# A change to a kernel

A Trainium2 kernel in raw Bass. Each change is traced through the code before it is run; then its result is given, and at the end why.

## The inputs

From the reference program:

~~~python
D_MODEL = 1024
BATCH = 1
SEQ = 256
DEPTH = 1
GRID_W = 64
ATTN_HEADS = 8
HEAD_DIM = 64
ATTN_WIDTH = ATTN_HEADS * HEAD_DIM
WIN_ROWS = 8
WIN_COLS = 16
Q_COLS = 16
BAND_COLS = 2 * WIN_COLS
CONV_WIDTH = D_MODEL - ATTN_WIDTH
CONV_K = 31
IN_WIDTH = 3 * ATTN_WIDTH + 2 * CONV_WIDTH
N_EXPERTS = 16
EC_CAPACITY_FACTOR = 2
EXPERT_FF = 2048
NORM_EPS = 1e-6
CTX_LEN = 256
N_ADA = 6
DIFF_HEADS = 8
DIFF_DH = 64
Q_W = 2 * DIFF_HEADS * DIFF_DH
K_W = 2 * DIFF_HEADS * DIFF_DH
V_W = DIFF_HEADS * 2 * DIFF_DH
ATTN_OUT = V_W
Q_BLK = 128
ROPE_BASE = 10000.0
SGU_CHUNK = 128
SGU_GROUPS = 8
SGU_W = 1024
SGU_GROUP_W = SGU_W // SGU_GROUPS
Z_W = 2 * SGU_W
GATE_W = 2 * D_MODEL
IN_W = Q_W + K_W + V_W + Z_W + GATE_W
PEER_HEADS = 8
PEER_N_KEYS = 128
PEER_N_EXPERTS = PEER_N_KEYS * PEER_N_KEYS
PEER_TOPK = 16
PEER_PK_DIM = 128
PEER_Q_DIM = 2 * PEER_PK_DIM
PEER_BLK = 128
RMS_EPS = 1e-6
_drawn_inputs = setup_inputs
def setup_inputs(seed=0):
    out = dict(first_inputs(seed))
    for name, value in second_inputs(seed + 1).items():
        if name != "x":
            out[name + "_2"] = value
    return out
def setup_inputs(seed=0):
    import zlib
    import numpy as np
    out = dict(_drawn_inputs(seed))
    spreads = {}
    factors = {'rpb': 3.313,
     'conv_ln_g': 3.01,
     'conv_ln_b': 3.164,
     'attn_out_g': 3.298,
     'conv_out_g': 3.202,
     'norm2_g': 4.326,
     'g_pre_mix_2': 6.353,
     'g_post_mix_2': 7.188,
     'g_pre_ffn_2': 2.728,
     'g_post_ffn_2': 8.0,
     'b_gate_2': 8.0,
     'lambda_q1_2': 4.053,
     'lambda_k1_2': 2.784,
     'lambda_q2_2': 8.0,
     'lambda_k2_2': 8.0,
     'subln_g_2': 8.0,
     'sgu_ln_g_2': 8.0,
     'sgu_ln_b_2': 8.0,
     'sgu_b_2': 8.0}
    for name, (base, spread) in spreads.items():
        noise = np.random.default_rng([zlib.crc32(name.encode()), seed]).standard_normal(out[name].shape)
        drawn = base * np.exp(spread * noise) if base else spread * noise
        out[name] = __import__('jax').numpy.asarray(drawn.astype(out[name].dtype))
    for name, factor in factors.items():
        out[name] = (out[name] * factor).astype(out[name].dtype)
    return out
~~~

## The kernel

This version passes the check below. Parts that the changes do not touch are left out, as marked.

~~~python
import concourse.bass as bass
import concourse.mybir as mybir
import numpy as np
F32 = mybir.dt.float32
U32 = mybir.dt.uint32
ALU = mybir.AluOpType
ACT = mybir.ActivationFunctionType
AX = mybir.AxisListType.X
MULT, ADD, SUB, MAX, EQ = ALU.mult, ALU.add, ALU.subtract, ALU.max, ALU.is_equal
NS = 6
SLOT = 4096
NARENA = 25904
# ... lines 13 to 36 left out
    def hit(self, owner, kind, *key, also=(), by=1):
        assert self.owner.setdefault(kind, owner) == owner, kind
        self.n[kind] = self.n.get(kind, 0) + by
        for name in ((kind, *key), *also):
            if self.dry:
                assert name not in self.value, name
                self.value[name] = kind, self.n[kind]
            else:
                assert self.value[name] == (kind, self.n[kind]), name
        return self.sem(kind), by
# ... lines 47 to 49 left out
    def wait_ge(self, *event):
        if event and not self.ev.dry:
            kind, n = self.ev.value[event]
            if self.seen.get(kind, 0) < n:
                self.eng.wait_ge(self.ev.sem(kind), n)
                self.seen[kind] = n
    def hit(self, *event, also=(), by=1):
        return self.ev.hit(self.own, *event, also=also, by=by)
    def step(self, ins):
        self.n += 1
        ins.then_inc(self.ev.sem(self.own), 1)
    def wait_step(self):
        if self.seen.get(self.own, 0) < self.n:
            self.eng.wait_ge(self.ev.sem(self.own), self.n)
            self.seen[self.own] = self.n
# ... lines 65 to 72 left out
        self.of = {}
        self.start()
    def start(self):
        self.ids, self.n, self.last = list(range(8)), 0, {}
# ... lines 77 to 81 left out
        before = self.last.get(b, ())
        self.last[b] = group
        self.of[group] = b
        return b, before
    def at(self, *group):
        return self.of.get(group, 0)
def build(nc, D, out):
    from contextlib import ExitStack
    ctx = ExitStack()
    with ctx:
        PK = ctx.enter_context(nc.sbuf_tensor("PK", [128, NPACK], F32))
        AR = ctx.enter_context(nc.sbuf_tensor("AR", [128, NARENA + NS * SLOT], F32))
        PS = ctx.enter_context(nc.psum_tensor("PS", [128, 8, 512], F32))
        ev = Events(lambda name: ctx.enter_context(nc.semaphore(name)))
        banks = Banks()
# ... lines 97 to 99 left out
        def ar(off, *shape):
            n = 1
            for s in shape:
                n *= s
            t = AR[:, off:off + n]
            if len(shape) == 2:
                return t.rearrange("p (a b) -> p a b", a=shape[0])
            if len(shape) == 3:
                return t.rearrange("p (a b c) -> p a b c", a=shape[0], b=shape[1])
            return t
        ident, ones = pk("ident"), pk("ones")
# ... lines 111 to 116 left out
        X, XN, HT, MOD, SM = ar(0, 2, 1024), ar(2048, 2, 1024), ar(4096, 8, 256), ar(6144, 48, 2), ar(6240, 208)
# ... lines 118 to 123 left out
        ss1, ssc, ssa, ss2, lm, ss3, ss4 = small(2), small(2), small(2), small(2), small(4), small(2), small(2)
        COL = small(64).rearrange("p (q j) -> p q j", q=8)
        lam, ssx, smv, ss2b = small(4), small(2), small(8), small(1)
# ... lines 127 to 136 left out
        TMPR, MX, LS, BIAS = ar(o + 9472, 256), ar(o + 9728, 32), ar(o + 9760, 16), ar(o + 9776, 8, 512)
# ... lines 138 to 140 left out
        LATER, OH = ar(o, 8, 384), ar(o + 4096, 2, 512)
        FIRST = ar(NARENA - 1280, 8, 128)
        XS = [(FIRST if e < 4 else LATER)[:, :, 32 * (e % 4 if e < 4 else e - 4):][:, :, 0:32] for e in range(16)]
        PLACES = [o, o + 5120, 4096]
        SG, HID = ar(o + 6144, 512), ar(o + 6656, 512)
# ... lines 146 to 152 stand in the diff
        CR, BD, REP, msk = ar(o + 640, 512), ar(SPARE + 4096, 16, 32), ar(o + 1152, 2, 4, 32), ar(o + 1472, 2)
        HCT, CX = ar(o + 1536, 8, 256), ar(o + 3584, 2, 1024)
# ... lines 155 to 161 left out
        BB = BU
        o = W0 + 4096
# ... lines 164 to 170 stand in the diff
        G1, G2, OO, Y2 = ar(o + 10240, 1024), ar(W0, 1024), XN, [ar(o + 8192, 1024), ar(o + 5120, 1024)]
        work = [(a, h) for a in range(2) for h in range(8)]
        Q1 = o + 4096
        QP = [ar(o + 14336, 16, 128), ar(o, 16, 128)]
# ... lines 175 to 184 left out
        PAIRS = ["q", "k", "v", "z0", "z2", "ga", "gs"]
        QX2 = QX.rearrange("p a h t -> p a (h t)")
# ... lines 187 to 192 stand in the diff
        COUNT = {P6: 10, SA: 11, SB: 12, SA0: 6, SA1: 7, S50: 0, S51: 1}
        IN = {}
        def weight(name, n):
            return D[name][n].rearrange("p (j n) -> p j n", j=8)
        def mixer_order():
            todo = []
            def do(text):
# ... lines 200 to 216 stand in the diff
                if 1 <= s <= 8:
# ... lines 218 to 229 stand in the diff
                             + [("cmb", s - 1)] * (9 <= s < 17) + [("exp", s)] * (s < 16) + [("ao", s - 3)] * (s >= 11))
            def steps(*groups):
# ... lines 232 to 250 stand in the diff
                    90: [("back", 1)], 94: [("bke", 1), ("gain2",), ("gain2p",)], 99: [("gain2e",)]}
# ... lines 252 to 256 left out
            for n in range(257):
# ... lines 258 to 275 left out
                if n == 253:
                    todo.append(("part", 1))
            assert not late
# ... lines 279 to 288 stand in the diff
            for dc in range(4):
                pieces = [(m, n, q) for m, q in AHEAD[dc] for n in range(2)]
                total, done = len(pieces), 0
                for b in range(16):
# ... lines 293 to 299 stand in the diff
                        for x in news:
                            todo.append(("pre", pre, *x))
# ... lines 302 to 314 left out
            todo += [("bias",), ("spread", 3, 3), ("biasb",)]
            return todo
        PHASE = expert_order()
# ... lines 318 to 330 stand in the diff
                elif (stage, *x) == ("rt0", 8):
                    new = {o + 16384: ("used", "wq", 0, 1), o + 18432: ("used", "wq", 0, 1), W0 + 2048: ("used", "wq", 3, 0)}
                free.update(new)
# ... lines 334 to 340 left out
        def tensor(pe, w):
            banks.start()
            def turn(by, tag, src, strided, a, *after, second=None):
# ... lines 344 to 654 left out
            def down(dc, i, blk):
# ... lines 656 to 667 left out
                x.then_inc(*w.hit("mm", *key, also=[("used", *key)] + [("mm", "eo", dc, q)] * (blk == 3)))
            def spread(dc, i):
# ... lines 670 to 679 left out
                x.then_inc(*w.hit("mm", "spread", dc, i, also=[("mm", "y", dc)] * (i == 3)))
            def quarter_turn(dc):
                b, before = banks.use("half", dc)
                w.wait_ge(*before)
# ... lines 684 to 690 stand in the diff
                r = PAIRS.index(m)
                for a in range(2):
                    b, before = banks.use("part", m, n, q, a)
# ... lines 694 to 698 left out
                    if a == 0:
                        x.then_inc(*w.hit("mm", "part", m, n, q, a))
# ... lines 701 to 711 left out
                x.then_inc(*w.hit("mm", "part", m, n, q, 1, also=[("used", *key)] if n else ()))
            def bias_pairs():
# ... lines 714 to 717 left out
                pe.matmul(PS[:, b, :], PAIRSUM, BIASB, start=True, stop=True).then_inc(*w.hit("mm", "bias4"))
# ... lines 719 to 734 left out
            def norm_turn(a):
                for tag, j in (("turned", 6), ("moved", 7)):
                    b, before = banks.use(tag, "h3", a)
                    w.wait_ge(*before)
                    w.wait_ge("xn4", a)
                    pe.transpose(PS[:, b, 0:128], XN[:, a, j * 128:(j + 1) * 128], ident).then_inc(*w.hit("mm", tag, "h3", a))
                if a == 0:
                    keep_busy("turn", n=2)
            def rope(x, n, a):
# ... lines 744 to 755 stand in the diff
                for n in range(2):
                    b, before = to[n]
                    w.wait_ge(*before)
                    p = slice(32 * (2 * n + a), 32 * (2 * n + a) + 32)
                    pe.matmul(PS[:, b, :], same32[p, r:r + 1].broadcast_to([32, 128]), BIASB[p, :], start=True, stop=False)
                w.wait_ge("in", *key)
                for event in h2m[a]:
                    w.wait_ge(*event)
# ... lines 764 to 770 stand in the diff
                    w.wait_ge(*before)
                    w.wait_ge("zn", a)
# ... lines 773 to 775 left out
                    x.then_inc(*w.hit("mm", "zmix", a, q))
            def zturn(a):
                turn("copied", "sg", U[:, a, :], False, a, ("zmix", a, 1))
            def bs(n, a):
                tokens(("bs", n, a), ("w_bs", n, a), SGT[a], 0, [("copied", "sg", a, 1)], True)
            def att_scores(ix):
# ... lines 782 to 785 left out
                w.wait_ge("kq", "q", 1, a)
# ... lines 787 to 818 left out
            def ba(n, a):
# ... lines 820 to 909 left out
            mine = {"norm_turn": norm_turn, "rope": rope, "rest": rest, "bs": bs, "zmix": zmix,
# ... lines 911 to 916 left out
        def vector(v, w):
            def rstd1(tag, dst, src, n, eps, *after):
                for event in after:
                    w.wait_ge(*event)
                v.tensor_scalar(dst, src, 1.0 / n, eps, MULT, ADD).then_inc(*w.hit("mean", tag))
            def rstd2(tag, dst):
                w.wait_ge("root", tag)
                v.reciprocal(dst, dst).then_inc(*w.hit("rstd", tag))
# ... lines 925 to 987 left out
                        v.tensor_scalar(AT[:, a, h * 64:(h + 1) * 64], PS[:, banks.at("at", h, 1), a * 64:(a + 1) * 64],
                                        LS[:, 2 * h + a:2 * h + a + 1], None, MULT).then_inc(*w.hit("at", h, a))
# ... lines 990 to 1124 left out
                v.tensor_copy(COL[:, 7, :], MOD[:, 24:32, 0]).then_inc(*w.hit("col"))
# ... lines 1126 to 1160 left out
            w.wait_ge("in", "final_g")
# ... lines 1162 to 1167 left out
            def gathered(dc, i):
# ... lines 1169 to 1172 left out
                v.tensor_copy(EO[:, i % 2, :], PS[:, BH + i % 2, 0:256]).then_inc(*w.hit("eo", dc, QUADS[dc][i]))
# ... lines 1174 to 1176 left out
                v.tensor_tensor(x, x, PS[:, YB[2 + dc % 2], a * 256:(a + 1) * 256], ADD).then_inc(*w.hit("x2", dc, a))
            def gained(dc, a):
# ... lines 1179 to 1185 stand in the diff
                v.tensor_tensor(HT[:, 2 * dc:2 * dc + 2, :], PS[:, banks.at("half", dc), :].rearrange("p (j t) -> p j t", j=2),
                                COL[:, 0, 2 * dc:2 * dc + 2].unsqueeze(2).broadcast_to([128, 2, 256]), MULT).then_inc(*w.hit("half", dc))
# ... lines 1188 to 1194 stand in the diff
            def first_sums():
                for a in range(2):
                    w.wait_ge("sumsq", "x3", 2, a)
                    w.wait_ge("sumsq", "x4", 2, a)
# ... lines 1199 to 1204 left out
            def bias_sum():
                w.wait_ge("mm", "part", LAST_PART[0], 1, LAST_PART[1], 1)
                v.tensor_copy(BIASB, PS[:, BB, :]).then_inc(*w.hit("bsum"))
            def bias_block():
                w.wait_ge("mm", "bias4")
                w.wait_ge("in", "b_gate")
                v.tensor_tensor(BIASB, PS[:, banks.at("bias4"), :], BGT, ADD).then_inc(*w.hit("bsum", 4, also=[("bias4",), ("biasb",)]))
            def both_norms(a):
                s3, s4 = ss3[:, a:a + 1], ss4[:, a:a + 1]
                w.wait_ge("sumsq", "x3", 3, a)
                w.wait_ge("pre8", a)
                w.step(v.scalar_tensor_tensor(s8[:, a:a + 1], s3, 1e-6, s8a[:, a:a + 1], MULT, ADD))
                w.wait_ge("sumsq", "x4", 3, a)
                w.wait_step()
# ... lines 1219 to 1225 stand in the diff
                elif stage == "spread":
# ... lines 1227 to 1242 left out
            both_norms(0)
            gained(3, 1)
            def norm_turn(a):
                d = HT[:, 6, a * 128:(a + 1) * 128]
                w.wait_ge("mm", "turned", "h3", a)
                w.wait_ge("col")
                v.tensor_scalar(d, PS[:, banks.at("turned", "h3", a), 0:128], COL[:, 0, 6:7], COL[:, 5, 6:7], MULT, ADD).then_inc(
# ... lines 1250 to 1276 stand in the diff
                w4 = src.rearrange("p (h q i f) -> p h q i f", h=8, q=2, i=2)
                r4 = RT[:, r, :].rearrange("p (h q i f) -> p h q i f", h=8, q=2, i=2)
# ... lines 1279 to 1281 left out
                w.step(v.tensor_tensor(w4[:, :, :, 1, :], w4[:, :, :, 1, :], sb, MULT))
# ... lines 1283 to 1305 stand in the diff
                    w.wait_ge("mm", "zmix", a, q)
                    for g in range(4 * q, 4 * q + 4):
                        u = U[:, a, g * 128:(g + 1) * 128]
                        i = v.scalar_tensor_tensor(u, PS[:, banks.at("zmix", a, q), (g % 4) * 128:(g % 4 + 1) * 128],
                                                   pk("sgub")[:, g:g + 1], u, ADD, MULT)
                    i.then_inc(*w.hit("zmix", a, q))
            def bs(n, a):
                w.wait_ge("mm", "bs", n, a)
                w.wait_ge("z", "gs", n, a)
                v.tensor_tensor(Y[:, a, n * 512:(n + 1) * 512], TMPG[:, a, n * 512:(n + 1) * 512], PS[:, banks.at("bs", n, a), :],
                                MULT).then_inc(*w.hit("bs", n, a))
            def att_exp(ix):
# ... lines 1318 to 1320 left out
                    w.step(v.tensor_reduce(d[:, q:q + 1], PS[:, banks.at("exp", ix, q), :], AX, MAX))
                    w.wait_step()
                    v.tensor_scalar(d[:, 2 + q:3 + q], d[:, q:q + 1], -0.125, None, MULT).then_inc(*w.hit("dm", ix, q))
            def att_combine(ix):
                ls = LSUM[:, 2 * ix:2 * ix + 2]
                w.wait_ge("exp", ix, 1)
# ... lines 1327 to 1333 left out
                v.scalar_tensor_tensor(AA[:, ix % 2, :], PP[:, ix % 2, 0, :], ls[:, 0:1], TT, MULT, SUB).then_inc(*w.hit("cmb", ix))
            def row_of(tag, col):
                if tag == "g1":
                    w.wait_ge("mm", "bs", 1, 0)
# ... lines 1338 to 1361 left out
                v.tensor_tensor(o3, o3, SSO[:, a * 8:a * 8 + 8].unsqueeze(2).broadcast_to([128, 8, 128]), MULT).then_inc(*w.hit("on", a))
# ... lines 1363 to 1365 left out
            def bae(n, a):
# ... lines 1367 to 1370 left out
                v.tensor_tensor(g, g, PS[:, banks.at("ba", n, a), :], MULT).then_inc(*w.hit("ba", n, a))
# ... lines 1372 to 1374 left out
            def ope(n, a):
# ... lines 1376 to 1380 left out
            def up1(a):
# ... lines 1382 to 1386 left out
            def up2(a):
# ... lines 1388 to 1391 left out
            def fn1(a):
                rstd1(("x5", a), ss6[:, a:a + 1], ss6[:, a:a + 1], 1024, 1e-6, ("sumsq", "x5", a))
            def fn2(a):
# ... lines 1395 to 1465 left out
            def row(ix, k):
                a, h = work[ix]
                off, _ = ROWS[ix, k]
                rows = AR[:, off:off + 1024]
# ... lines 1470 to 1472 left out
            def rt5(ix):
# ... lines 1474 to 1484 left out
                if ix == 15:
                    for k in range(12, 16):
                        v.tensor_scalar(LAST[:, k - 12, :], ident, GT[:, ix, k:k + 1], None, MULT).then_inc(*w.hit("gated_row", k))
            def part(a):
                w.wait_ge("mm", "row", 8 * a + 7, 5 if a else 7)
                for g in (1, 3):
                    v.tensor_copy(PART[:, g, :], PS[:, ACC[a][g], :]).then_inc(*w.hit("part_b", a, g, also=[("part", a, g)]))
            def leave(a):
                w.wait_ge("row", "g2", 1)
                for m in range(2):
                    b = banks.at("leave", a, m)
                    w.wait_ge("sumsq", "out", a, m)
# ... lines 1497 to 1502 left out
                rstd2(("out", a), SMX[:, a, 2:3])
                w.wait_ge("rstd", ("out", a))
                for m in range(2):
# ... lines 1506 to 1512 stand in the diff
                    "norm_turn": norm_turn,
                    "fte": ffn_turn, "qse": query_mean, "rt1": rt1, "rt2": rt2, "rt3": rt3, "rt4": rt4, "row": row, "rt5": rt5, "part": part, "leave": leave}
# ... lines 1515 to 1517 left out
        def scalar(act, w):
            def root(tag, dst):
                w.wait_ge("mean", tag)
                act.activation(dst, dst, ACT.Sqrt).then_inc(*w.hit("root", tag))
            def row_square(tag, a, ss):
                act.activation(XN[:, a, :], X[:, a, :], ACT.Square, accum_out=ss).then_inc(*w.hit("sumsq", tag, a))
            def copied(tag, dst, a):
                for q in range(2):
                    w.wait_ge("mm", "copied", tag, a, q)
                    act.copy(dst[:, 4 * q:4 * q + 4, :], PS[:, banks.at("copied", tag, a, q), :].rearrange("p (j t) -> p j t", j=4)).then_inc(
# ... lines 1528 to 1541 left out
            def softmax(i):
                for h in (2 * i, 2 * i + 1):
                    w.wait_ge("mx", h)
                    for a in range(2):
                        act.activation(S1[:, h % 4, a, :], S1[:, h % 4, a, :], ACT.Exp, bias=MX[:, 16 + 2 * h + a:17 + 2 * h + a],
                                       accum_out=LS[:, 2 * h + a:2 * h + a + 1]).then_inc(*w.hit("soft", h, a))
# ... lines 1548 to 1628 left out
            def context_value(n, a):
                w.wait_ge("mm", "vc", n, a)
                act.copy(VC[:, a, n * 512:(n + 1) * 512], PS[:, banks.at("vc", n, a), :]).then_inc(*w.hit("vc", n, a))
            for e in range(16):
# ... lines 1633 to 1644 left out
                if e < 4:
                    j = 2 * e + 1
                    w.wait_ge("mm", "xsa", j)
                    act.activation(LATER[:, j, :], PS[:, banks.at("xsa", j), 0:384], ACT.Copy, scale=pk("g2")[:, j:j + 1]).then_inc(
                        *w.hit("xsa", j))
                w.wait_ge("mm", "hdt", e)
                act.copy(HDT[e].rearrange("p a b -> p (a b)"), PS[:, BH, :]).then_inc(*w.hit("hdt", e))
                if e == 1:
# ... lines 1653 to 1655 left out
                    for a in range(2):
                        act.activation(CX[:, a, :], IN["ctx",][:, a, :], ACT.Square, accum_out=ssx[:, a:a + 1]).then_inc(
                            *w.hit("sumsq", "cx", a))
                    root("cx", ssx)
            def squares(dc, a):
                f = slice(dc * 256, (dc + 1) * 256)
                s3 = ss3[:, a:a + 1] if dc == 3 else SQ3[:, a, dc:dc + 1]
                w.wait_ge("x2", dc, a)
                if dc + a:
                    w.wait_ge("sumsq", "x3", *((dc, 0) if a else (dc - 1, 1)))
                act.activation(JUNK[:, 0, :], X[:, a, f], ACT.Square, scale=1.0 / 32, accum_out=s3).then_inc(*w.hit("sumsq", "x3", dc, a))
            def gained_squares(dc, a):
                f = slice(dc * 256, (dc + 1) * 256)
                s4 = ss4[:, a:a + 1] if dc == 3 else SQ4[:, a, dc:dc + 1]
# ... lines 1670 to 1683 stand in the diff
                        squares(x[0], a)
                        gained_squares(x[0], a)
                elif stage == "piece":
# ... lines 1687 to 1698 left out
            def norm_turn(a):
                w.wait_ge("mm", "moved", "h3", a)
                act.activation(HT[:, 7, a * 128:(a + 1) * 128], PS[:, banks.at("moved", "h3", a), 0:128],
# ... lines 1702 to 1712 stand in the diff
                    if m == "z2":
                        i = act.activation(d, d, ACT.Gelu, accum_out=smv[:, 2 * a + n:2 * a + n + 1])
                    else:
                        i = act.activation(d, d, ACT.Gelu if m == "z0" else ACT.Sigmoid)
                    i.then_inc(*w.hit("z", m, n, a))
# ... lines 1718 to 1729 stand in the diff
            def att_exp(ix):
                for q in range(2):
# ... lines 1732 to 1734 left out
                    act.activation(PP[:, ix % 2, q, :], PS[:, banks.at("exp", ix, q), :], ACT.Exp, bias=DM[:, ix, 2 + q:3 + q], scale=0.125,
                                   accum_out=LSUM[:, 2 * ix + q:2 * ix + q + 1]).then_inc(*w.hit("exp", ix, q))
            def att_combine(ix):
                w.wait_ge("lsl", ix)
                w.wait_ge("exp", ix, 1)
                if ix:
                    w.wait_ge("cmb", ix - 1)
                act.activation(TT, PP[:, ix % 2, 1, :], ACT.Copy, scale=LSUM[:, 2 * ix + 1:2 * ix + 2]).then_inc(*w.hit("tt", ix))
            def att_turn(ix):
                w.wait_ge("mm", "att", ix)
                if ix > 1:
                    w.wait_ge("mm", "av", ix - 2)
                act.copy(ATT[:, ix % 2, :], PS[:, banks.at("att", ix), :]).then_inc(*w.hit("att", ix))
            def att_out(ix):
                a, h = work[ix]
# ... lines 1750 to 1753 left out
                act.activation(PS[:, b, 0:128], PS[:, b, 0:128], ACT.Square, accum_out=SSO[:, a * 8 + h:a * 8 + h + 1]).then_inc(
                    *w.hit("osq", ix))
            def ope(n, a):
                b = banks.at("y2sq", n, a)
                w.wait_ge("y2", n, a)
                act.activation(PS[:, b, :], PS[:, b, :], ACT.Square, accum_out=ssy[:, 2 * a + n:2 * a + n + 1]).then_inc(
                    *w.hit("y2sq", n, a))
            def up2(a):
# ... lines 1762 to 1765 left out
            def qm(h, a):
# ... lines 1767 to 1769 left out
                w.wait_ge("bs", 1, h // 4)
                act.copy(d, PS[:, banks.at("qp", h, a), 0:256].rearrange("p (q t) -> p q t", q=2)).then_inc(*w.hit("qp", h, a))
# ... lines 1772 to 1774 left out
                act.activation(SQP[:, i % 2, :].rearrange("p (q t) -> p q t", q=2), d, ACT.Square).then_inc(*w.hit("qsq", h, a))
            def rt4(ix):
                w.wait_ge("smx", ix)
                act.activation(GT[:, ix, :], BV[:, ix, :], ACT.Exp, bias=SMX[:, ix, 0:1], accum_out=SMX[:, ix, 1:2]).then_inc(
                    *w.hit("gate", ix))
            def back(a):
                for q in range(2):
                    w.wait_ge("mm", "hb", a, q)
                    act.copy(HB[:, a, q * 512:(q + 1) * 512], PS[:, banks.at("hb", a, q), :]).then_inc(*w.hit("hb", a, q))
# ... lines 1784 to 1794 left out
            def last_row(k):
# ... lines 1796 to 1800 left out
                act.activation(LAST[:, k - 12, :], LAST[:, k - 12, :], ACT.Copy, scale=one).then_inc(*w.hit("last", k))
            def part(a):
                w.wait_ge("mm", "row", 8 * a + 7, 5 if a else 7)
                for g in (0, 2):
                    act.copy(PART[:, g, :], PS[:, ACC[a][g], :]).then_inc(*w.hit("part_a", a, g, also=[("part", a, g)]))
            def leave(a):
# ... lines 1807 to 1809 left out
                for m in range(2):
                    w.wait_ge("mm", "leave", a, m)
# ... lines 1812 to 1818 stand in the diff
                    "fte": ffn_turn, "qme": qm, "qse": lambda h, a: root(("q", 8 * a + h), RQ[:, a, 2 * h:2 * h + 2]), "rt4": rt4, "bke": back, "act": weights, "last": last_row, "part": part, "leave": leave}
            for stage, *x in ORDER:
                if stage in mine:
                    mine[stage](*x)
        def gpsimd(pool, w):
# ... lines 1824 to 1842 left out
            def row(ix, k):
                off, free = ROWS[ix, k]
                w.wait_ge("ei", ix)
                w.wait_ge(*free)
# ... lines 1847 to 1852 left out
        def sync(sp, w):
            user, turn, ids = {}, [0], [list(range(NS))]
# ... lines 1855 to 1875 left out
            first = iter((5, 2, 3, 1, 0, 4, 5, 2, 0, 3, 4, 5, 1, 2, 3, 4, 5, 0, 1, 2, 3, 4, 5, 0, 1))
# ... lines 1877 to 1931 left out
            for stage, *x in PHASE:
                if stage == "pre":
                    early(*x)
                elif stage == "down":
                    if x == [0, 1, 1]:
                        w.wait_ge("mm", "upw", 15, 3)
                    elif x == [0, 1, 2]:
                        load(NS + 2, ("final_g",), D["final_g"].partition_broadcast(128), 1024)
                        sp.dma_start(BGT, D["b_gate_2"]).then_inc(*w.hit("bgate", also=[("in", "b_gate")], by=16))
                    elif x == [1, 0, 0]:
                        user[S50] = user[S51] = user[5]
# ... lines 1943 to 1953 stand in the diff
                    square(("w_bs", *x), "w_branch_sgu_2", x[0])
                elif stage == "take" and x[0] == 0:
# ... lines 1956 to 2089 left out
~~~

## The check

Each version is built for the chip and then run in the instruction-level simulator with its race detector on. The run must end, and the outputs must be finite and agree with the reference within bounds. A version can fail by a data race, a semaphore race, a deadlock, NaN or inf, wrong values, a read of memory that it has not written, or a refusal by the build. The simulator fills memory that was never written with NaN and refuses most reads of bytes that still belong to an earlier tile.

## Change 1, to the kernel above

~~~diff
--- before.py
+++ after.py
@@ -146,7 +146,7 @@
         GEQ, SHZ, BGT = ar(3072, 4, 256), ar(2048, 6, 63), ar(2432, 512)
         HDT = [ar(o + (16384, 18432, 12288, 14336)[e // 4] + e % 4 * 512, 4, 128) for e in range(16)]
         JUNK, BIASB, EO = ar(o + 20480, 2, 256), ar(o + 20992, 512), ar(o + 22528, 2, 256)
-        XG = ar(o, 2, 1024)
+        XG3, GAP = ar(o + 23040, 2, 256), ar(o, 2, 1024)
         o += 7680
         SPARE = o + 1536
         LG, AFT, TV, TI, TF = ar(o, 2, 16), ar(o + 32, 2, 256), ar(o + 544, 32), ar(o + 576, 32).bitcast(U32), ar(o + 608, 32)
@@ -164,7 +164,7 @@
         KX, VX, QX, Y = ar(o, 8, 256), ar(o + 2048, 2, 1024), ar(o + 4096, 2, 8, 128), ar(o + 6144, 2, 1024)
         U, VV, GA = ar(o + 8192, 2, 1024), ar(o + 10240, 2, 1024), ar(o + 12288, 2, 1024)
         SGT = [ar(o + 10240, 8, 128), ar(o + 11264, 8, 128)]
-        RT, TMPG = ar(3072, 2, 512), ar(o + 14336, 2, 1024)
+        RT, TMPG = ar(2048, 4, 512), ar(o + 14336, 2, 1024)
         PP, TT, AA, ATT = ar(o + 16384, 2, 2, 512), ar(o + 18432, 512), ar(o + 18944, 2, 512), ar(o + 19968, 2, 512)
         DM, PAIRSUM, OYT = pk("wr").rearrange("p (x d) -> p x d", x=16), pk("wr"), HT
         DG = {"g1": ar(o + 4096, 8, 128), "g2": ar(o + 5120, 8, 128)}
@@ -187,6 +187,8 @@
         INTO = {"q": QX2, "k": Y, "v": VX, "z0": U, "z2": VV, "ga": GA, "gs": TMPG}
         def part_of(m, a, n):
             return INTO[m][:, a, n * 512:(n + 1) * 512]
+        def first_part_of(m, a, n):
+            return GAP[:, a, n * 512:(n + 1) * 512] if m == "ga" else part_of(m, a, n)
         P6, SA, SB, SA0, SA1, S50, S51 = range(15, 22)
         place = [NARENA + i * SLOT for i in range(NS)] + [W0, SPARE, o + 21504, o + 14336, o, o + 16384, *PLACES]
         place += [2048, o + 8192, o + 2048, o + 8192, o + 10240, NARENA + 5 * SLOT, NARENA + 5 * SLOT + 2048]
@@ -200,17 +202,11 @@
                 for word in text.split():
                     stage, *x = word.split(".")
                     todo.append((stage, *(int(i) if i.isdigit() else i for i in x)))
-            do("norm_turn.0 rest.k.0 norm_turn.1 x3 rest.k.1 turned.k.0.0 turned.k.1.0 rest.q.0 rope.k.0.0 rope.k.1.0 turned.k.0.1 turned.k.1.1")
-            do("rest.v.0 rope.k.0.1 rope.k.1.1 turned.q.0.0 turned.q.1.0 rest.v.1 rope.q.0.0 rope.q.1.0 rest.q.1 turned.q.0.1 turned.q.1.1")
-            do("rest.z2.0 rope.q.0.1 rope.q.1.1")
-            first = [("rest", "z2", 1), ("zn1",), ("rest", "z0", 0), ("zn2",), ("zn3",), ("rest", "ga", 0), ("zmix", 0), ("rest", "gs", 0),
-                     ("zturn", 0), ("bs", 0, 0), ("bs", 1, 0)]
-            then = [("rest", "z0", 1), ("zmix", 1), ("rest", "ga", 1), ("zturn", 1), ("rest", "gs", 1), ("bs", 0, 1), ("bs", 1, 1)]
-            def filler(fill):
-                while fill:
-                    todo.append(fill.pop(0))
-                    if todo[-1][0] in ("rest", "bs"):
-                        return
+            do("norm_turn.0 rest.k.0 norm_turn.1 x3_root ga turned.k.0.0 turned.k.1.0 rest.k.1 turned.k.0.1 turned.k.1.1 rest.q.0 rope.k.0.0 rope.k.1.0")
+            do("turned.q.0.0 turned.q.1.0 rest.z2.0 rope.k.0.1 rope.k.1.1 bend.z2.0 rest.z0.0 rope.q.0.0 rope.q.1.0 zn1.0 bend.z0.0 rest.ga.0 zn2.0 zn3.0")
+            do("bend.ga.0 rest.gs.0 bend.gs.0")
+            fill = ["rest.v.0", "rest.v.1", "x3", "zmix.0", "zturn.0 rest.q.1 turned.q.0.1 turned.q.1.1", "rest.z2.1", "rope.q.0.1 rope.q.1.1 rest.z0.1", "",
+                    "bs.0.0", "bs.1.0"]
             for s in range(10):
                 if s < 8:
                     todo.append(("sc", s))
@@ -218,12 +214,11 @@
                     todo.append(("cmb", s - 1))
                 if s < 8:
                     todo.append(("exp", s))
-                filler(first)
+                do(fill[s])
                 if 1 <= s <= 8:
                     todo.append(("trn", s - 1))
                 if s >= 2:
                     todo += [("av", s - 2), ("ao", s - 2)]
-            assert not first
             pairs = []
             for s in range(8, 19):
                 pairs.append([("sc", s)] * (s < 16) + [("trn", s - 2)] * (10 <= s < 18) + [("av", s - 3)] * (s >= 11)
@@ -232,19 +227,17 @@
                 for x in groups:
                     todo.extend(x)
             steps([("hn1", 0), ("hn2", 0)], pairs[0])
-            filler(then)
-            steps(pairs[1], [("ht", 0), ("hte", 0), ("gain1",)], pairs[2], [("ba", 0, 0), ("bae", 0, 0), ("gain1p",), ("gain1e",)], pairs[3])
-            steps([("ba", 1, 0), ("bae", 1, 0)], pairs[4])
-            filler(then)
-            steps([("yt", 0), ("yte", 0)], pairs[5], [("op", 0, 0), ("ope", 0, 0)], pairs[6], [("op", 1, 0), ("ope", 1, 0)], pairs[7])
-            filler(then)
-            steps([("up1", 0), ("up2", 0)], pairs[8], [("fn1", 0), ("fn2", 0)], pairs[9], [("ft", 0), ("fte", 0)], pairs[10])
+            do("rest.ga.1")
+            steps(pairs[1], [("ht", 0), ("hte", 0), ("gain1",)], pairs[2], [("ba", 0, 0), ("bae", 0, 0), ("gain1p",), ("gain1e",)])
+            do("bend.z2.1 bend.z0.1")
+            steps(pairs[3], [("ba", 1, 0), ("bae", 1, 0), ("zn1", 1)], pairs[4], [("yt", 0), ("yte", 0), ("zn2", 1), ("zn3", 1)])
+            steps(pairs[5], [("op", 0, 0), ("ope", 0, 0)], pairs[6], [("op", 1, 0), ("ope", 1, 0), ("zmix", 1)], pairs[7])
+            do("rest.gs.1")
+            steps([("up1", 0), ("up2", 0)], [("zturn", 1)], pairs[8], [("fn1", 0), ("fn2", 0)], pairs[9], [("ft", 0), ("fte", 0)], pairs[10])
             todo += [("take", 0), ("qm", 0, 0), ("qme", 0, 0), ("rt0", 0), ("qs", 0, 0), ("qm", 1, 0), ("rt1", 0), ("rt2", 0), ("qse", 0, 0),
                      ("qme", 1, 0), ("qs", 1, 0), ("back", 0), ("bke", 0), ("rt3", 0), ("rt4", 0), ("rt5", 0),
                      ("qse", 1, 0)]
-            filler(then)
-            filler(then)
-            assert not then
+            do("bend.gs.1 bend.ga.1 bs.0.1 bs.1.1")
             late = {12: [("hn1", 1)], 14: [("hn2", 1), ("ht", 1)], 18: [("hte", 1)], 22: [("ba", 0, 1)], 25: [("bae", 0, 1)],
                     26: [("ba", 1, 1)], 29: [("bae", 1, 1)], 30: [("yt", 1)], 32: [("yte", 1)], 34: [("op", 0, 1)], 38: [("ope", 0, 1), ("op", 1, 1)],
                     42: [("ope", 1, 1)], 44: [("up1", 1)], 46: [("up2", 1)], 48: [("fn1", 1)], 50: [("fn2", 1), ("ft", 1)], 54: [("fte", 1)],
@@ -279,10 +272,10 @@
             return todo
         ORDER = mixer_order()
         HEADS = [tuple(x) for stage, *x in ORDER if stage == "qm"]
-        RING = [5, 2, 3, 4]
+        RING = [3, 4, 5, 2]
         QUADS = [[0, 1, 2, 3]] * 3 + [[2, 3, 0, 1]]
-        AHEAD = [[]] + [[(m, q) for m in ("k", "q", "v", "z2", "z0")] for q in range(3)]
-        AHEAD[3] += [(m, q) for m in ("ga", "gs") for q in range(3)]
+        AHEAD = [[]] + [[(m, q) for m in PAIRS[:6]] for q in range(3)]
+        AHEAD[3] += [("gs", q) for q in range(3)]
         FIRST_PART, LAST_PART = AHEAD[1][0], AHEAD[3][-1]
         def expert_order():
             todo, pre = [], 0
@@ -293,7 +286,7 @@
                     if dc < 3:
                         upto = total * (b - 2) // 13 if b > 2 else 0
                     else:
-                        upto = (10 * (b - 2) // 5 if b < 8 else 10 + 12 * (b - 7) // 8) if b > 2 else 0
+                        upto = (9 * (b - 2) // 5 if b < 8 else 9 + 9 * (b - 7) // 8) if b > 2 else 0
                     here = pieces[done:upto]
                     news = [(m, q) for m, n, q in here if n == 0]
                     if dc < 3:
@@ -318,13 +311,15 @@
         ROWS = {}
         def row_places():
             halves = [[NARENA + i * SLOT, NARENA + i * SLOT + 2048] for i in RING]
-            free = {o + 21504: ("zn", 1)}
+            free = {}
             for i, event in ((2, ("wq", 0, 0)), (0, ("w_bs", 0, 1)), (1, ("w_bs", 1, 1))):
                 free.update({k: ("used", *event) for k in halves[i]})
             bufs = list(free)
             for stage, *x in ORDER:
                 new = {}
-                if (stage, *x) == ("yt", 1):
+                if (stage, *x) == ("bs", 1, 1):
+                    new[o + 21504] = ("zn", 1)
+                elif (stage, *x) == ("yt", 1):
                     new[o + 2048] = ("used", "w_ba", 1, 1)
                 elif (stage, *x) == ("qme", 3, 1):
                     new = {k: ("used", "wq", 1, 0) for k in halves[3]}
@@ -684,7 +679,7 @@
                 for a in range(2):
                     w.wait_ge("xg", dc, a)
                     for j in (2 * dc, 2 * dc + 1):
-                        x = pe.transpose(PS[:, b, (j % 2 * 2 + a) * 128:(j % 2 * 2 + a + 1) * 128], XG[:, a, j * 128:(j + 1) * 128], ident)
+                        x = pe.transpose(PS[:, b, (j % 2 * 2 + a) * 128:(j % 2 * 2 + a + 1) * 128], X[:, a, j * 128:(j + 1) * 128], ident)
                 x.then_inc(*w.hit("mm", "half", dc))
             def piece(m, n, q):
                 key = ("pre", m, q)
@@ -744,12 +739,12 @@
                 b, before = banks.use("kq", x, n, a)
                 w.wait_ge(*before)
                 w.wait_ge("rope", x, n, a)
-                r = a
+                r = 2 * n + a
                 for j in range(4):
                     i = pe.transpose(PS[:, b, j * 128:(j + 1) * 128], RT[:, r, j * 128:(j + 1) * 128], ident)
                 i.then_inc(*w.hit("mm", "kq", x, n, a))
             def rest(m, a):
-                key = ("w_in2", m, a if m in ("z0", "ga", "gs") else 0)
+                key = ("w_in2", m, 0 if m in ("k", "v") else a)
                 to = [banks.use("joined", m, n, a) for n in range(2)]
                 r = PAIRS.index(m)
                 w.wait_ge("biasb")
@@ -764,7 +759,7 @@
                 for n in range(2):
                     for j in (6, 7):
                         x = pe.matmul(PS[:, to[n][0], :], HT[:, j, a * 128:(a + 1) * 128], IN[key][:, n, j - 6, :], start=False, stop=(j == 7))
-                    x.then_inc(*w.hit("mm", "rest", m, n, a, also=[("used", *key)] if n and (a or m in ("z0", "ga", "gs")) else ()))
+                    x.then_inc(*w.hit("mm", "rest", m, n, a, also=[("used", *key)] if n and (a or m not in ("k", "v")) else ()))
             def zmix(a):
                 for q in range(2):
                     b, before = banks.use("zmix", a, q)
@@ -1179,7 +1174,9 @@
                 f = slice(dc * 256, (dc + 1) * 256)
                 w.wait_ge("in", "final_g")
                 w.wait_ge("x2", dc, a)
-                v.tensor_tensor(XG[:, a, f], X[:, a, f], IN["final_g",][:, f], MULT).then_inc(
+                if dc < 3:
+                    w.wait_ge("sumsq", "x3", dc, a)
+                v.tensor_tensor(XG3[:, a, :] if dc == 3 else X[:, a, f], X[:, a, f], IN["final_g",][:, f], MULT).then_inc(
                     *w.hit("xg", dc, a, also=[("used", "final_g")] if dc == 3 and a else ()))
             def quarter_turn(dc):
                 w.wait_ge("mm", "half", dc)
@@ -1188,7 +1185,7 @@
             def piece(m, n, q):
                 if q:
                     for a in range(2):
-                        d = part_of(m, a, n)
+                        d = first_part_of(m, a, n)
                         w.wait_ge("mm", "part", m, n, q, a)
                         w.wait_ge("part", m, n, q - 1, a)
                         v.tensor_tensor(d, d, PS[:, banks.at("part", m, n, q, a), :], ADD).then_inc(*w.hit("summed", m, n, q, a, also=[("part", m, n, q, a)]))
@@ -1219,7 +1216,7 @@
                 v.tensor_tensor(s4, s4, s8[:, a:a + 1], ADD).then_inc(*w.hit("mean", ("x4", a)))
                 rstd2(("x4", a), s4)
                 w.wait_ge("rstd", ("x4", a))
-                v.tensor_scalar(XN[:, a, 768:1024], XG[:, a, 768:1024], s4, None, MULT).then_inc(*w.hit("xn4", a))
+                v.tensor_scalar(XN[:, a, 768:1024], XG3[:, a, :], s4, None, MULT).then_inc(*w.hit("xn4", a))
             for stage, *x in PHASE:
                 if stage == "bias":
                     bias_sum()
@@ -1250,27 +1247,29 @@
                     *w.hit("turned", "h3", a))
                 if a == 0:
                     both_norms(1)
-            def x3():
+            def x3_root():
                 w.step(v.tensor_tensor(ss3, ss3, ss3a, ADD))
                 w.wait_step()
                 rstd1("x3", ss3, ss3, 1, 1e-6)
                 rstd2("x3", ss3)
+            def x3():
                 w.wait_ge("rstd", "x3")
                 for i in range(2):
-                    v.tensor_scalar(X[:, i, :], XG[:, i, :], ss3[:, i:i + 1], None, MULT).then_inc(*w.hit("x3", i))
+                    w.step(v.tensor_scalar(X[:, i, 0:768], X[:, i, 0:768], ss3[:, i:i + 1], None, MULT))
+                    v.tensor_scalar(X[:, i, 768:1024], XG3[:, i, :], ss3[:, i:i + 1], None, MULT).then_inc(*w.hit("x3", i))
             def rest(m, a):
                 for n in range(2):
                     d = part_of(m, a, n)
                     w.wait_ge("mm", "rest", m, n, a)
-                    w.wait_ge("part", m, n, 2, a)
+                    w.wait_ge(*(("ga", a) if m == "ga" else ("part", m, n, 2, a)))
                     v.scalar_tensor_tensor(d, d, ss4[:, a:a + 1], PS[:, banks.at("joined", m, n, a), :], MULT, ADD).then_inc(
                         *w.hit("joined", m, n, a))
             def rope(x, n, a):
-                r = a
+                r = 2 * n + a
                 src = part_of(x, a, n)
                 w.wait_ge("joined", x, n, a)
-                if (x, n) != ("k", 0):
-                    w.wait_ge("mm", "kq", *{("k", 1): ("k", 0), ("q", 0): ("k", 1), ("q", 1): ("q", 0)}[x, n], a)
+                if x == "q":
+                    w.wait_ge("mm", "kq", "k", n, a)
                 w.wait_ge("mm", "moved", "h3", 1)
                 w.step(v.tensor_tensor(RT[:, r, :].rearrange("p (h d) -> p h d", h=8), src.rearrange("p (h d) -> p h d", h=8),
                                        cos[:, a, :].unsqueeze(1).broadcast_to([128, 8, 64]), MULT))
@@ -1283,23 +1282,21 @@
                 w.wait_step()
                 w.step(v.tensor_tensor(r4[:, :, :, 1, :], r4[:, :, :, 1, :], w4[:, :, :, 0, :], ADD))
                 v.tensor_tensor(r4[:, :, :, 0, :], r4[:, :, :, 0, :], w4[:, :, :, 1, :], SUB).then_inc(*w.hit("rope", x, n, a))
-            def zn1():
-                for a in range(2):
-                    m = smv[:, 2 * a:2 * a + 1]
-                    w.wait_ge("z", "z2", 1, a)
-                    w.step(v.tensor_scalar(m, m, smv[:, 2 * a + 1:2 * a + 2], 1.0 / 1024, ADD, MULT))
-                    w.wait_step()
-                    v.tensor_scalar(VV[:, a, :], VV[:, a, :], m, None, SUB).then_inc(*w.hit("zc", a))
-            def zn2():
-                rstd1("zv", smv[:, 4:6], smv[:, 4:6], 1024, 1e-5, ("sumsq", "zv", 1))
-                rstd2("zv", smv[:, 4:6])
-            def zn3():
-                w.wait_ge("rstd", "zv")
+            def zn1(a):
+                m = smv[:, 2 * a:2 * a + 1]
+                w.wait_ge("z", "z2", 1, a)
+                w.step(v.tensor_scalar(m, m, smv[:, 2 * a + 1:2 * a + 2], 1.0 / 1024, ADD, MULT))
+                w.wait_step()
+                v.tensor_scalar(VV[:, a, :], VV[:, a, :], m, None, SUB).then_inc(*w.hit("zc", a))
+            def zn2(a):
+                rstd1(("zv", a), smv[:, 4 + a:5 + a], smv[:, 4 + a:5 + a], 1024, 1e-5, ("sumsq", "zv", a))
+            def zn3(a):
+                rstd2(("zv", a), smv[:, 4 + a:5 + a])
+                w.wait_ge("rstd", ("zv", a))
                 w.wait_ge("in", "rows")
-                for a in range(2):
-                    w.step(v.scalar_tensor_tensor(VV[:, a, :], VV[:, a, :], smv[:, 4 + a:5 + a], IN["rows",][:, 0, :], MULT, MULT))
-                    w.wait_step()
-                    v.tensor_tensor(VV[:, a, :], VV[:, a, :], IN["rows",][:, 1, :], ADD).then_inc(*w.hit("zn", a))
+                w.step(v.scalar_tensor_tensor(VV[:, a, :], VV[:, a, :], smv[:, 4 + a:5 + a], IN["rows",][:, 0, :], MULT, MULT))
+                w.wait_step()
+                v.tensor_tensor(VV[:, a, :], VV[:, a, :], IN["rows",][:, 1, :], ADD).then_inc(*w.hit("zn", a))
             def zmix(a):
                 w.wait_ge("z", "z0", 1, a)
                 for q in range(2):
@@ -1506,7 +1503,7 @@
                     d = OUTS[a][:, m * 512:(m + 1) * 512]
                     w.wait_ge("leave", a, m)
                     v.scalar_tensor_tensor(d, d, SMX[:, a, 2:3], X[:, a, m * 512:(m + 1) * 512], MULT, ADD).then_inc(*w.hit("out", a, m))
-            mine = {"x3": x3, "rest": rest, "turned": rope, "zn1": zn1, "zn2": zn2, "zn3": zn3, "zmix": zmix, "bs": bs, "exp": att_exp,
+            mine = {"x3_root": x3_root, "x3": x3, "rest": rest, "turned": rope, "zn1": zn1, "zn2": zn2, "zn3": zn3, "zmix": zmix, "bs": bs, "exp": att_exp,
                     "cmb": att_combine, "gain1": lambda: row_of("g1", COL[:, 3, :]), "gain2": lambda: row_of("g2", COL[:, 4, :]),
                     "gain1e": lambda: row_copied("g1", G1), "gain2e": lambda: row_copied("g2", G2),
                     "hn1": hn1, "hn2": hn2, "hte": heads_turn, "bae": bae, "ope": ope, "up1": up1, "up2": up2, "fn1": fn1, "fn2": fn2,
@@ -1670,14 +1667,14 @@
                 w.wait_ge("xg", dc, a)
                 if dc + a:
                     w.wait_ge("sumsq", "x4", *((dc, 0) if a else (dc - 1, 1)))
-                act.activation(JUNK[:, 1, :], XG[:, a, f], ACT.Square, scale=1.0 / 32, accum_out=s4).then_inc(*w.hit("sumsq", "x4", dc, a))
+                act.activation(JUNK[:, 1, :], XG3[:, a, :] if dc == 3 else X[:, a, f], ACT.Square, scale=1.0 / 32, accum_out=s4).then_inc(*w.hit("sumsq", "x4", dc, a))
                 if dc == 3:
                     root(("x4", a), s4)
             def piece(m, n, q):
                 if q == 0:
                     for a in range(2):
                         w.wait_ge("mm", "part", m, n, q, a)
-                        act.copy(part_of(m, a, n), PS[:, banks.at("part", m, n, q, a), :]).then_inc(*w.hit("part", m, n, q, a))
+                        act.copy(first_part_of(m, a, n), PS[:, banks.at("part", m, n, q, a), :]).then_inc(*w.hit("part", m, n, q, a))
             for stage, *x in PHASE:
                 if stage == "spread" and x[1] == 3 and x[0] < 3:
                     for a in range(2):
@@ -1702,11 +1699,11 @@
                                ACT.Identity, scale=COL[:, 0, 7:8], bias=COL[:, 5, 7:8]).then_inc(*w.hit("moved", "h3", a))
                 if a == 0:
                     gained_squares(3, 1)
-                else:
-                    root("x3", ss3)
-            def rest(m, a):
-                if m in ("q", "k", "v"):
-                    return
+            def gate_moved():
+                for a in range(2):
+                    w.wait_ge("part", "ga", 1, 2, a)
+                    act.copy(GA[:, a, :], GAP[:, a, :]).then_inc(*w.hit("ga", a))
+            def bend(m, a):
                 for n in range(2):
                     d = part_of(m, a, n)
                     w.wait_ge("joined", m, n, a)
@@ -1718,12 +1715,10 @@
             def rope(x, n, a):
                 dst = KX[:, 4 * n:4 * n + 4, a * 128:(a + 1) * 128] if x == "k" else QX[:, a, 4 * n:4 * n + 4, :]
                 w.wait_ge("mm", "kq", x, n, a)
-                w.wait_ge("x3", 1)
                 act.copy(dst, PS[:, banks.at("kq", x, n, a), :].rearrange("p (j t) -> p j t", j=4)).then_inc(*w.hit("kq", x, n, a))
-            def zn1():
-                for a in range(2):
-                    w.wait_ge("zc", a)
-                    act.activation(Y[:, a, :], VV[:, a, :], ACT.Square, accum_out=smv[:, 4 + a:5 + a]).then_inc(*w.hit("sumsq", "zv", a))
+            def zn1(a):
+                w.wait_ge("zc", a)
+                act.activation(Y[:, a, :], VV[:, a, :], ACT.Square, accum_out=smv[:, 4 + a:5 + a]).then_inc(*w.hit("sumsq", "zv", a))
             def zturn(a):
                 w.wait_ge("mm", "zmix", a, 1)
                 copied("sg", SGT[a], a)
@@ -1812,7 +1807,8 @@
                     act.activation(QP[a][:, 4 * m:4 * m + 4, :].rearrange("p a t -> p (a t)"), PS[:, banks.at("leave", a, m), :], ACT.Square,
                                    accum_out=SMX[:, a, 2 + m:3 + m]).then_inc(*w.hit("sumsq", "out", a, m))
                 root(("out", a), SMX[:, a, 2:3])
-            mine = {"norm_turn": norm_turn, "rest": rest, "rope": rope, "zn1": zn1, "zn2": lambda: root("zv", smv[:, 4:6]), "zturn": zturn,
+            mine = {"norm_turn": norm_turn, "x3_root": lambda: root("x3", ss3), "ga": gate_moved, "bend": bend, "rope": rope, "zn1": zn1,
+                    "zn2": lambda a: root(("zv", a), smv[:, 4 + a:5 + a]), "zturn": zturn,
                     "exp": att_exp, "cmb": att_combine, "trn": att_turn, "ao": att_out,
                     "hn1": lambda a: root(("on", a), SSO[:, a * 8:a * 8 + 8]), "yte": lambda a: copied("yt", OYT[:, :, a * 128:(a + 1) * 128], a), "ope": ope,
                     "up1": lambda a: root(("y2", a), ss5[:, a:a + 1]), "up2": up2, "fn1": lambda a: root(("x5", a), ss6[:, a:a + 1]),
@@ -1943,11 +1939,11 @@
                         ids[0], turn[0] = [2, 3, 4], 0
                     down(*x)
             user[5] = user[S50]
-            turn[0], ids[0] = 0, RING
+            turn[0], ids[0] = 2, RING
             for stage, *x in ORDER:
-                if stage == "rest" and (x[1] == 0 or x[0] in ("z0", "ga", "gs")):
+                if stage == "rest" and (x[1] == 0 or x[0] not in ("k", "v")):
                     ring(("w_in2", x[0], x[1]), D["w_in_2"][PAIRS.index(x[0]), 3].rearrange("p (n j c) -> p n j c", n=2, j=2), 2, 2, 512)
-                elif stage == "zn1":
+                elif stage == "zn1" and x[0] == 0:
                     w.wait_ge("mm", "y", 3)
                     load(NS + 2, ("rows",), D["rows"].partition_broadcast(128), 2, 1024)
                 elif stage == "bs" and x[1] == 0:
~~~

### Trace

1. Hunks, in diff order.
   - `XG` becomes `XG3 = ar(o + 23040, 2, 256)` and `GAP = ar(o, 2, 1024)`.
   - `RT` grows to four 512-column rows at 2048.
   - `first_part_of` sends "ga" parts to `GAP`.
   - `mixer_order` is rewritten: `x3_root`, `ga`, `bend`, per-a `zn1/zn2/zn3`, and `x3` moved into the score loop.
   - `RING`, `AHEAD`, the piece pacing and the row places change.
   - On PE, the half turn reads `X`, rope uses `r = 2 * n + a`, and the `rest` keys are per a except for k and v.
   - On vector, `gained` writes `X` in place or `XG3`, x3 and zn are split, and rope uses `r = 2 * n + a`.
   - On scalar, there are `gate_moved` and `bend`, and rope loses its wait on `x3`.
   - On sync, the ring starts at turn 2 and "rows" loads at `zn1` with a = 0.

2. Where do the two values of `o` stand? `X`, `XN`, `HT`, `MOD` and `SM` fill 0 to 6448. The lines that set `o` before `GAP` are left out, but the layout can be cross-checked. Later, `o = W0 + 4096`. There `ATT` is `ar(o + 19968, 2, 512)` and ends at o+20992, and place NS+2 is `o + 21504`. `BIASB` is at the earlier o+20992 to 21504 and is still read by PE in `rest`. It fits exactly between `ATT` and place NS+2 if the two values of `o` are equal. The old rope had `w.wait_ge("x3", 1)` before writing `KX = ar(o, 8, 256)`, which is needed exactly when `XG` at the earlier `o` shares KX's bytes. The old load of rows waited for `("mm", "y", 3)`, which fits `EO` at o+22528 lying under the rows. So both values are the same address.

3. `X` in place. For dc < 3, `gained` overwrites `X[:, a, f]`. Does that destroy data that `squares` still reads? The added `w.wait_ge("sumsq", "x3", dc, a)` holds the write until that scalar read has completed. For dc = 3, X keeps x2 and the gained value goes to `XG3`. The PE `half` turn waits on `("xg", dc, a)` before reading `X`; x3 rescales X much later. This closes.

4. `GAP` and `KX` share o to o+2048. `gate_moved` reads `GAP` after `("part", "ga", 1, 2, a)` and writes `GA`; `KX` is written by a later scalar instruction in `rope`. The Trainium skill's PSUM page calls ScalarE's queue strict FIFO. The KX write is further held behind `("mm", "kq", ...)`, which follows rope work on vector. Vector's "ga" `rest` waits on `("ga", a)`. No suspicion remains on the producer of `GA`.

5. `RT` on 2048 to 4096 covers `XN`. The last PE reads of XN's last quarter are `norm_turn(1)`, and vector's rope waits on `("mm", "moved", "h3", 1)`. Rows are r = 0 to 3 for (n, a); q reuses the row of k with the same n and a, and waits for `("mm", "kq", "k", n, a)`. That closes.

6. `rest` keys: k and v load once at a = 0 and are released at a = 1; the other tensors load and are released for each a. The sync condition `x[0] not in ("k", "v")` matches PE's key and its `also`. These agree.

7. `XG3` against the other tenants of its bytes. `XG3` occupies o+23040 to o+23552: a = 0 at 23040 to 23296, a = 1 at 23296 to 23552. The load `load(NS + 2, ("rows",), D["rows"].partition_broadcast(128), 2, 1024)` starts at o+21504 and takes 2048 columns, so it ends at o+23552. Its second row, 22528 to 23552, covers `EO` and all of `XG3`. Does anything hold the load until XG3 is dead?

8. XG3's readers: scalar `gained_squares(3, a)`, vector `both_norms(a)` for `xn4`, and vector `x3()` with `X[:, i, 768:1024] = XG3[:, i, :] * ss3`. On sync, the walk to `zn1.0` issues the ring loads of k.0, q.0, z2.0 and z0.0: four loads over the four ids of `RING`, so none recycles a slot used by another of them. Then comes `w.wait_ge("mm", "y", 3)`. That count comes from the last spread on PE, which precedes `x2` of dc = 3 and hence every XG3 access.

9. Does the former tenant of place NS+2 close it? `final_g` is released by `("used", "final_g")`, hit with `xg` (3, 1). The body of `load` is left out; granting that it waits on that event, the DMA is ordered after XG3's writes and after `both_norms(0)`, which vector runs before `gained(3, 1)`. The reads for a = 1 and those of `x3` come later. `both_norms(1)` runs inside `norm_turn(0)` on vector and reads `XG3[:, 1, :]`; `gained_squares(3, 1)` runs on scalar after `xg` (3, 1). No printed wait on sync names `xn4`, `sumsq x4` or `x3`. The rows DMA therefore has no printed order against these reads of o+23296 to 23552.

10. `x3` is worse placed still. ORDER has `zn1.0`, `zn2.0 zn3.0`, then the score loop, with `x3` at `fill[2]`. Vector's `zn3(0)` waits on `("in", "rows")` before vector reaches `x3`. So when x3 reads `XG3`, the rows have certainly landed, and columns 768 to 1024 of X would be built from the second row of "rows". The values would be finite and wrong. Before the change x3 read `XG` at `o`, which the rows never touch.

11. Could the ring loads order sync behind `xn4(1)`? They wait for the slots' earlier users, which are weights consumed by PE or earlier stages; `xn4` is hit by vector later, and PE reads it only in `norm_turn`. The `rest` matmuls that would follow it release the four ring loads afterwards, and sync does not need them before "rows". The exact slot lines are left out, but no printed line supplies such an order.

12. Remaining places. `zn1(a)` squares into `Y[:, a, :]` while k parts live in `Y`; for a = 0, k's ropes precede on vector, and `zc` follows them. `fill` has ten entries for s = 0 to 9, the loop's range. `rstd1` on `smv[:, 4 + a:5 + a]` uses separate columns. These give no earlier fault.

13. Ranking: the rows DMA and the reads of `XG3[:, 1, :]` by scalar and vector are unordered, and this is met first, with the race detector on. The overwritten operand of `x3` would follow as wrong values. The forecast is a data race on SBUF between the "rows" load and the readers of `XG3`; wrong values are the second candidate if a hidden wait orders those early reads.

Verdict before the run: it fails with a data race (chance of passing: 5 in 100).

### Result

The version failed with a data race.

~~~text
RaceCondition: Single-core race (core 0)
READ(AR) without proper synchronization with prior op WRITE(AR) that updates s_slot8 to 32, but this READ only waited on s_slot8 >= 16. The prior op is SDMA packets on HWDGE queue of SP (qSPDynamicHW) engines 0,1,2,3,4,5,6,7,8,9,10,11,12,13,14,15 (#249 on engine 0).
Prior Instruction I-510 :  SP DMACopy wait:S[s_xg]>=8 out=[dt.float32@AR_set+32048:[[50480, 128], [1, 2048]]] in=[dt.float32@in_rows_set:[[0, 128], [1, 2048]]] queue=qSPDynamicHW mode=Copy oob_is_err=True cce_op=AluOpType.bypass single_packet=False ant_dge_precooked=True  update:S[s_slot8]+=16
Current Instruction I-10911 : ACT Activation wait:S[s_sumsq]>=23 out=[dt.float32@AR_set+31280:[[50480, 128], [1, 256]], dt.float32@AR_set+6255:[[50480, 128], [1, 1]]] in=[dt.float32@AR_set+33840:[[50480, 128], [1, 256]], 0, 0.03125, 0] func=ActivationFunctionType.Square  update:S[s_sumsq]++1
~~~

## Trying a fix

Step 9 found this race: s_slot8 at 32 marks the rows DMA, whose 2048 columns from 32048 cover `XG3[:, 1, :]` at 33840, read by `gained_squares(3, 1)`. The DMA waited only for `s_xg` at 8. Step 10's `x3` needs the same cure: it must run before `zn3` and release the load.

~~~diff
--- before.py
+++ after.py
@@ -204,7 +204,7 @@
                     todo.append((stage, *(int(i) if i.isdigit() else i for i in x)))
             do("norm_turn.0 rest.k.0 norm_turn.1 x3_root ga turned.k.0.0 turned.k.1.0 rest.k.1 turned.k.0.1 turned.k.1.1 rest.q.0 rope.k.0.0 rope.k.1.0")
-            do("turned.q.0.0 turned.q.1.0 rest.z2.0 rope.k.0.1 rope.k.1.1 bend.z2.0 rest.z0.0 rope.q.0.0 rope.q.1.0 zn1.0 bend.z0.0 rest.ga.0 zn2.0 zn3.0")
+            do("turned.q.0.0 turned.q.1.0 rest.z2.0 rope.k.0.1 rope.k.1.1 bend.z2.0 rest.z0.0 rope.q.0.0 rope.q.1.0 x3 zn1.0 bend.z0.0 rest.ga.0 zn2.0 zn3.0")
             do("bend.ga.0 rest.gs.0 bend.gs.0")
-            fill = ["rest.v.0", "rest.v.1", "x3", "zmix.0", "zturn.0 rest.q.1 turned.q.0.1 turned.q.1.1", "rest.z2.1", "rope.q.0.1 rope.q.1.1 rest.z0.1", "",
+            fill = ["rest.v.0", "rest.v.1", "", "zmix.0", "zturn.0 rest.q.1 turned.q.0.1 turned.q.1.1", "rest.z2.1", "rope.q.0.1 rope.q.1.1 rest.z0.1", "",
                     "bs.0.0", "bs.1.0"]
             for s in range(10):
@@ -1946,4 +1946,5 @@
                 elif stage == "zn1" and x[0] == 0:
                     w.wait_ge("mm", "y", 3)
+                    w.wait_ge("x3", 1)
                     load(NS + 2, ("rows",), D["rows"].partition_broadcast(128), 2, 1024)
                 elif stage == "bs" and x[1] == 0:
~~~

Vector waits for `sumsq` x4 (3, 1) in `both_norms(1)` before `x3`, and `x3` is the last reader of `XG3`, so one wait for `("x3", 1)` orders the load after every read. The matmuls that vector needs before `x3` use the four ring loads issued earlier, so the wait closes no cycle. `fill` keeps ten entries. The remaining risk is a second fault hidden by the first, in the rewritten order or the left-out ring code. Chance of passing: 77 in 100.

The patched version failed with a data race.

~~~text
RaceCondition: Single-core race (core 0)
WRITE(AR) without proper synchronization with prior op READ(AR) which is Activation instruction #172, but this WRITE is only synchronized with Activation instructions through #171.
Prior Instruction I-10921 : ACT TensorCopy wait:S[s_summed]>=47 out=[dt.float32@AR_set+22832:[[50480, 128], [1, 1024]]] in=[dt.float32@AR_set+10544:[[50480, 128], [1, 1024]]]  update:S[s_ga]++1
Current Instruction I-10925 : ACT TensorCopy wait:S[s_mm]>=422 out=[dt.float32@AR_set+10544:[[50480, 128], [256, 4], [1, 128]]] in=[dt.float32@PS_set+1536:[[4096, 128], [1, 512]]]  update:S[s_kq]++1
~~~

### A second try, on top of the first

The first fault is gone: the rows race no longer shows, and one it hid now does. The prior op is `gate_moved` for a = 0, reading `GAP` at 10544, which is `o`, 1024 columns, into 22832, which is o+12288 (`GA`). The current op is ACT's first k copy in `rope`, which writes `KX` at 10544 and waits only for `s_mm` at 422. Nothing it has waited for covers ACT's #172. Step 4 rested on FIFO order within ACT, but the check wants a read on the same engine to be known complete. Change 1 put `GAP` there and also dropped the `x3` wait. `KX` spans both rows of `GAP`, so the k copies need `("ga", 1)`, whose count includes `("ga", 0)`. `QX` lies past `GAP` and needs nothing.

~~~diff
--- before.py
+++ after.py
@@ -1716,4 +1716,6 @@
                 dst = KX[:, 4 * n:4 * n + 4, a * 128:(a + 1) * 128] if x == "k" else QX[:, a, 4 * n:4 * n + 4, :]
                 w.wait_ge("mm", "kq", x, n, a)
+                if x == "k":
+                    w.wait_ge("ga", 1)
                 act.copy(dst, PS[:, banks.at("kq", x, n, a), :].rearrange("p (j t) -> p j t", j=4)).then_inc(*w.hit("kq", x, n, a))
             def zn1(a):
~~~

ACT issues both `ga` copies before any k copy in ORDER, so the wait is on earlier work of its own queue and cannot deadlock; it orders both reads of `GAP` before `KX` is written. `RT` over `OO` looks ordered, since PE turns the last q rows before `av` of head 4. The risk is a further same-engine hazard in left-out code, such as the ring or the row places. Chance of passing: 70 in 100.

The patched version passed the check.

The pass confirms both orders together: the rows load after `x3`, and the k copies after `gate_moved`; the first patch alone left the second race, the second was not run without the first, and the patched version was not run on a chip. The patch cures both races. It gives up the change's place for `x3` in the score loop. "The DMA waited only for `s_xg` at 8" is too narrow: sync had also passed `w.wait_ge("mm", "y", 3)`, which precedes every `XG3` access. "`KX` spans both rows of `GAP`, so the k copies need `("ga", 1)`" asks too much of half of them: the copies with n = 0 write only o to o+1024, the row of `GAP` for a = 0, so `("ga", 0)` would do there, and only those with n = 1 need `("ga", 1)`.

## Why change 1 failed

The first rule: a DMA's write must be ordered after every read of the old bytes, on each engine. An increment that the writer of `XG3` gives says nothing of reads that follow it. It comes from the race report. Before the change `x3` read `XG` at o, clear of the rows.

A chip would be harmed by this first fault, by the code: vector's `zn3(0)` waits for "rows" before `x3` reads `XG3`, so `x3` always reads row data.

The second rule: the check wants a compute instruction's write ordered by a wait or an explicit drain after an earlier read of the same bytes, even when one engine does both. It comes from the second report. Neither run shows that a chip would be harmed by this second fault. Before the change ACT read no `GAP` at these bytes, and the k copies waited for `x3`, which was then the last reader of `XG` there.

The trace in hindsight. Steps 7 to 9 decided the first fault: the rows end at o+23552, cover `XG3`, and no printed sync wait follows its readers. The message names one of the readers in step 9. Its addresses give 10544 for both values of o, settling step 2; the release through `xg` (3, 1), granted in step 9, is confirmed.

Step 4 missed the second fault. Its `("mm", "kq", ...)` wait does not order the KX write after `gate_moved`, so its close rested on ScalarE's FIFO alone, and the first try's run refused that.

Step 10's wrong values were not seen in a run, since the race report came first. The patched version avoids them by running `x3` before `zn1.0` and holding the load of the rows until `("x3", 1)`. Step 11 rested on left-out slot lines; the race bears it out.

To carry over. When a change moves a buffer or makes it live longer, add up every later load's full column range over its bytes, and check that each later writer is ordered, by its own wait, through a chain of waits or by an explicit drain, after the buffer's last readers and not only after the buffer's own writer, even when reader and later writer share an engine.
